# A change to a kernel

A Trainium2 kernel in Tile. Each change is traced through the code before it is run; then its result is given, and at the end why.

## The inputs

From the reference program:

~~~python
D_MODEL = 2048
BATCH = 1
SEQ = 256
DEPTH = 1
CHUNK = 64
D_MIX = D_MODEL
D_MLSTM = D_MIX // 2
MLSTM_HEADS = 4
MLSTM_HEAD_DIM = D_MLSTM // MLSTM_HEADS
D_RGLRU = D_MIX - D_MLSTM
RG_BLOCKS = 8
RG_BLOCK_DIM = D_RGLRU // RG_BLOCKS
CONV_WIDTH = 4
RG_C = 8.0
D_FF = 5632
FFN_WEIGHT = 0.5
ALPHA = float((2 * DEPTH) ** 0.25)
BETA = float((8 * DEPTH) ** -0.25)
LN_EPS = 1e-5
N_SUBLAYERS = 3
IN_COLS = 4 * D_MLSTM + 2 * MLSTM_HEADS + 2 * D_RGLRU
kernel_name = "hybrid_mlstm_rglru_macaron_block"
_drawn_inputs = setup_inputs
def setup_inputs(seed: int = 0) -> dict:
    key = jax.random.key(seed)
    ks = jax.random.split(key, 24)
    nrm = jax.random.normal
    f32 = jnp.float32
    x = nrm(ks[0], (BATCH, SEQ, D_MODEL), f32)
    c = nrm(ks[1], (BATCH, D_MODEL), f32)
    w_ada = nrm(ks[2], (DEPTH, D_MODEL, N_SUBLAYERS * 3 * D_MODEL), f32) * D_MODEL ** -0.5
    b_ada = 0.01 * nrm(ks[3], (DEPTH, N_SUBLAYERS * 3 * D_MODEL), f32)
    ffn1_w13 = nrm(ks[4], (DEPTH, D_MODEL, 2 * D_FF), f32) * D_MODEL ** -0.5
    ffn1_w2 = nrm(ks[5], (DEPTH, D_FF, D_MODEL), f32) * (D_FF ** -0.5 * BETA)
    w_in = nrm(ks[6], (DEPTH, D_MODEL, IN_COLS), f32) * D_MODEL ** -0.5
    f_start = 4 * D_MLSTM + MLSTM_HEADS
    b_in = 0.01 * nrm(ks[7], (DEPTH, IN_COLS), f32)
    b_in = b_in.at[:, f_start:f_start + MLSTM_HEADS].add(
        jnp.linspace(3.0, 6.0, MLSTM_HEADS, dtype=f32))
    mlstm_norm_g = 1.0 + 0.02 * nrm(ks[8], (DEPTH, MLSTM_HEADS, MLSTM_HEAD_DIM), f32)
    rg_conv_w = nrm(ks[9], (DEPTH, CONV_WIDTH, D_RGLRU), f32) * CONV_WIDTH ** -0.5
    rg_conv_b = 0.01 * nrm(ks[10], (DEPTH, D_RGLRU), f32)
    rg_wa = nrm(ks[11], (DEPTH, RG_BLOCKS, RG_BLOCK_DIM, RG_BLOCK_DIM), f32) * RG_BLOCK_DIM ** -0.5
    rg_ba = 0.01 * nrm(ks[12], (DEPTH, D_RGLRU), f32)
    rg_wx = nrm(ks[13], (DEPTH, RG_BLOCKS, RG_BLOCK_DIM, RG_BLOCK_DIM), f32) * RG_BLOCK_DIM ** -0.5
    rg_bx = 0.01 * nrm(ks[14], (DEPTH, D_RGLRU), f32)
    a_pow = jax.random.uniform(ks[15], (DEPTH, D_RGLRU), f32, 0.9, 0.999)
    p = a_pow ** (1.0 / RG_C)
    rg_lambda = jnp.log(p) - jnp.log1p(-p)
    w_out = nrm(ks[16], (DEPTH, D_MIX, D_MODEL), f32) * (D_MIX ** -0.5 * BETA)
    ffn2_w13 = nrm(ks[17], (DEPTH, D_MODEL, 2 * D_FF), f32) * D_MODEL ** -0.5
    ffn2_w2 = nrm(ks[18], (DEPTH, D_FF, D_MODEL), f32) * (D_FF ** -0.5 * BETA)
    ln_g = 1.0 + 0.02 * nrm(ks[19], (DEPTH, N_SUBLAYERS, D_MODEL), f32)
    ln_b = 0.01 * nrm(ks[20], (DEPTH, N_SUBLAYERS, D_MODEL), f32)
    return {"x": x, "c": c, "w_ada": w_ada, "b_ada": b_ada,
            "ffn1_w13": ffn1_w13, "ffn1_w2": ffn1_w2,
            "w_in": w_in, "b_in": b_in, "mlstm_norm_g": mlstm_norm_g,
            "rg_conv_w": rg_conv_w, "rg_conv_b": rg_conv_b,
            "rg_wa": rg_wa, "rg_ba": rg_ba, "rg_wx": rg_wx, "rg_bx": rg_bx,
            "rg_lambda": rg_lambda, "w_out": w_out,
            "ffn2_w13": ffn2_w13, "ffn2_w2": ffn2_w2,
            "ln_g": ln_g, "ln_b": ln_b}
def setup_inputs(seed=0):
    import zlib
    import numpy as np
    out = dict(_drawn_inputs(seed))
    spreads = {}
    factors = {'b_ada': 4.294,
     'mlstm_norm_g': 8.0,
     'rg_conv_b': 8.0,
     'rg_ba': 8.0,
     'rg_bx': 8.0,
     'ln_b': 2.912}
    for name, (base, spread) in spreads.items():
        noise = np.random.default_rng([zlib.crc32(name.encode()), seed]).standard_normal(out[name].shape)
        drawn = base * np.exp(spread * noise) if base else spread * noise
        out[name] = __import__('jax').numpy.asarray(drawn.astype(out[name].dtype))
    for name, factor in factors.items():
        out[name] = (out[name] * factor).astype(out[name].dtype)
    return out
~~~

## The kernel

This version passes the check below. Parts that the changes do not touch are left out, as marked.

~~~python
from contextlib import ExitStack, contextmanager
from itertools import chain
import numpy as np
import concourse.bass as bass
import concourse.tile as tile
from concourse import mybir
from concourse._compat import with_exitstack
from concourse.masks import make_identity
F32 = mybir.dt.float32
F32R = mybir.dt.float32r
AF = mybir.ActivationFunctionType
ALU = mybir.AluOpType
P = 128
D = 2048
S = 256
KT = D // P
NT = S // P
# ... lines 18 to 22 left out
RG_C = 8.0
ALPHA = float(2.0 ** 0.25)
EPS = 1e-5
GRP = 8
STAGES = (3, 4, 4, 5)
RAMP = 24
KEPT = 3
EARLY = ((0, 0), (0, 1), (1, 0), (1, 1))
RAMP_RATE = (1.0, 0.8, 1.0, 0.6)
FFN1_RATE = 0.88
MIX_RATE = 0.5
FFN2_RATE = (0.8, 0.3)
SLOT = 2176
DOUBLE = ()
BY_DMA = ()
class Held:
    def __init__(self, tile):
        self.tile = tile
    def __getitem__(self, key):
        if isinstance(self.tile, list):
            p, t, c = key
            return self.tile[t][p, c]
        return self.tile[key]
@with_exitstack
def block_kernel(ctx: ExitStack, tc: tile.TileContext, a: dict, out: bass.AP):
    nc = tc.nc
    cst = ctx.enter_context(tc.tile_pool(name="cst", bufs=1))
    big = ctx.enter_context(tc.tile_pool(name="big", bufs=1))
    wp = ctx.enter_context(tc.tile_pool(name="wp", bufs=1))
    psp = ctx.enter_context(tc.tile_pool(name="psp", bufs=8, space=bass.MemoryType.PSUM))
    sm = ctx.enter_context(tc.tile_pool(name="sm", bufs=4))
    ph = ctx.enter_context(tc.tile_pool(name="ph", bufs=1))
    def slot(name, dtype=F32):
        return ph.tile([P, SLOT], dtype, tag="slot", bufs=6, name=name)
    def spare():
        return [slot(w, F32R)[:, 0:2048] for w in ("sh", "sl")]
# ... lines 59 to 64 stand in the diff
        if wide[0] and n_raw[0] % 3 == 0:
            return slot(name)[:, 0:D]
        return wp.tile([P, 2048], F32, tag="raw", bufs=4, name=name)
    credit = [0.0, 0.0]
# ... lines 69 to 75 stand in the diff
        raw, name, into = tile
        hi, lo = into() if into else [wp.tile([P, 2048], F32R, tag=w, bufs=3, name=w[0] + name) for w in ("hi", "lo")]
        step = 512 if fine[0] else 2048
        cols = [slice(c, c + step) for c in range(0, 2048, step)]
        for w in cols:
            act.copy(cut(hi, w), like(raw[:, w], hi))
        for w in cols:
            low.tensor_sub(cut(lo, w), like(raw[:, w], lo), cut(hi, w).bitcast(F32))
        return hi, lo
    def load_w(src, name, into=None):
        return split(load(src, name, into), nc.scalar, nc.vector)
    def cut(t, w):
        return t[:, w] if len(t.shape) == 2 else t[:, w.start // P:w.stop // P, :]
    def like(ap, t):
        return ap if len(t.shape) == 2 else ap.rearrange("p (a b) -> p a b", b=P)
    class Pinned:
        def __init__(self, engine):
            self.engine = engine
            self.last = None
        def __getattr__(self, op):
            def issue(*args, **kw):
                self.last = getattr(self.engine, op)(*args, **kw)
                tc.keep_in_program_order(self.last)
                return self.last
            return issue
    V, A, G, T, Q = (Pinned(e) for e in (nc.vector, nc.scalar, nc.gpsimd, nc.tensor, nc.sync))
    def queue():
        return Q if wide[0] else nc.sync
    @contextmanager
    def behind():
        with ExitStack() as stack:
            for e in (V, A, G):
                stack.enter_context(tc.issue_after(e.last.ins))
            yield
    ident = cst.tile([P, P], F32, name="ident")
    make_identity(nc, ident)
    mhalf = cst.tile([P, 1], F32, name="mhalf")
    nc.gpsimd.memset(mhalf, -0.5)
    def rows_of(ps, col):
        for k in range(4):
            T.matmul(ps[:, k * P:(k + 1) * P], col[:, k:k + 1].to_broadcast([P, P]), ident, start=True, stop=True)
    def idle(ps, n):
        for _ in range(n):
            T.matmul(ps[:, 0:P], ident, ident, start=True, stop=True)
    def row_tile(name):
        return big.tile([P, D], F32, tag="row", bufs=2, name=name)
    scb = row_tile("scb")
    sc = cst.tile([P, KT], F32, name="sc")
    nc.scalar.dma_start(sc, a["c"])
    nc.scalar.activation(sc, sc, AF.Silu)
    c_rows = [bank(f"pc{n}") for n in range(4)]
    idle(c_rows[3], 9)
    for n in range(4):
        rows_of(c_rows[n], sc[:, 4 * n:4 * n + 4])
    def tokens(name):
        return big.tile([P, NT, D], F32, tag="x", name=name)
    x = Held(tokens("x0"))
    u2 = big.tile([P, KT, 2, S], F32R, name="u2")
    uh, ul = u2[:, :, 0, :], u2[:, :, 1, :]
    badac = cst.tile([P, 3, 3, KT], F32, name="badac")
    adac = cst.tile([P, 3, 3, KT], F32, name="adac")
    modc = adac[:, :, 0:2, :]
    gate = Held(row_tile("gate0"))
    dr = ctx.enter_context(tc.tile_pool(name="dr", bufs=1, space=bass.MemoryType.DRAM))
    rowd = dr.tile([KT, P], F32, name="rowd")
    xd = dr.tile([P, NT, D], F32, name="xd")
    todo = list(enumerate(_ada_tiles()))
    def ada_tile(vec=nc.vector, parts=1, raw=None):
        i, (s, j, kt) = todo.pop(0)
        raw = raw_tile(f"ada{i}") if raw is None else raw
        base = badac[:, s, j, kt:kt + 1]
        cs = [slice(n * D // parts, (n + 1) * D // parts) for n in range(parts)]
        for c in cs:
            queue().dma_start(raw[:, c], a["w_ada"][i][:, c])
        for n, c in enumerate(cs):
            to = adac[:, s, j, kt:kt + 1] if n == parts - 1 else sc[:, n:n + 1]
            vec.tensor_tensor_reduce(raw[:, c], raw[:, c], scb[:, c], 1.0, base, ALU.mult, ALU.add, to)
            base = to
    def ada_until(s, j, kt):
        while any(key == (s, j, kt) for _, key in todo):
            ada_tile(V if wide[0] else nc.vector)
    def tick():
        credit[0] += credit[1]
        while todo and credit[0] >= 1.0:
            credit[0] -= 1.0
            ada_tile(V if wide[0] else nc.vector)
    def gate_rows(s, weight):
        ps = bank(f"adag{s}")
        nc.tensor.transpose(ps[0:KT, 0:P], adac[:, s, 2, :], ident)
        row = sm.tile([KT, P], F32, tag="grow", bufs=1, name=f"grow{s}")
        nc.scalar.mul(row, ps[0:KT, 0:P], weight)
        nc.gpsimd.dma_start(rowd, row)
        if s == 2:
            gate.tile = row_tile("gate2")
        nc.gpsimd.dma_start(gate[:, :], rowd.rearrange("a b -> (a b)").rearrange("(o n) -> o n", o=1).to_broadcast([P, D]))
    def rstd_of(var, name):
        v = sm.tile([P, 1], F32, tag="ve", name="ve" + name)
        nc.gpsimd.tensor_scalar_add(v, var, EPS)
        r = sm.tile([P, 1], F32, tag="rs", name="rs" + name)
        nc.gpsimd.tensor_tensor(r, v, mhalf, op=ALU.pow)
        return r
    def modulate(s, ns, k0, k, act=nc.scalar, vec=nc.vector, kept=None):
        for kt in range(k0, k0 + k, 2):
            w = min(2, k0 + k - kt)
            ps = bank(f"tu{s}_{kt}")
            for j in range(w):
                for t in range(NT):
                    nc.tensor.transpose(ps[:, j * S + t * P:j * S + (t + 1) * P],
                                        ns[t][:, (kt + j) * P:(kt + j + 1) * P], ident)
            u = sm.tile([P, 2, S], F32, tag="u", bufs=2, name=f"u{s}_{kt}")
            if kept is not None:
                kept.extend(u[:, j, :] for j in range(w))
# ... lines 188 to 192 left out
            end = vec.tensor_sub(ul[:, kt:kt + w, :], u[:, 0:w, :], uh[:, kt:kt + w, :].bitcast(F32))
        return cast, end
    def ln_rows(s):
        gb = []
        for w in ("ln_g", "ln_b"):
            r = raw_tile(f"{w}{s}")
            nc.sync.dma_start(r, a[w][s:s + 1, :].to_broadcast([P, D]))
            gb.append(r)
# ... lines 201 to 209 left out
    def mov_t(ps, hl, acth, actl, k0, t, first, last, pe=nc.tensor, **kw):
        hi, lo = hl
        tk = slice(t * P, (t + 1) * P)
        for j in range(4):
# ... lines 214 to 217 left out
            end = pe.matmul(o, actl[:, k0 + j, tk], cut(hi, w), start=False, stop=last and j == 3, **kw)
        return end
    def mov_u(ps, hl, k, t, first, last, between=lambda: None, both=True):
# ... lines 221 to 228 left out
        if both:
            mov_low(ps, hl, k, t, last)
    def mov_low(ps, hl, k, t, last=False):
        o = like(ps, hl[0])
        for j in range(4):
            w = slice(j * 512, (j + 1) * 512)
            T.matmul(o, ul[:, 4 * k + j, t * P:(t + 1) * P], cut(hl[0], w), start=False, stop=last and j == 3)
    def mov_w(pss, hl, acth, actl, k0, first, last, pe=nc.tensor):
        for t in range(NT):
            end = mov_t(pss[t], hl, acth, actl, k0, t, first, last, pe)
        return end
# ... lines 240 to 243 left out
    def residual(s, t, n, y, sts, add=None):
# ... lines 245 to 247 left out
        (add or (nc.gpsimd if sts else nc.vector)).tensor_add(x[:, t, c], x[:, t, c], g)
# ... lines 249 to 253 left out
    def rstd_in_order(var, nm, sign=1.0):
        v = sm.tile([P, 1], F32, tag="ve", name="ve" + nm)
        G.tensor_scalar(v, var, sign, EPS, op0=ALU.mult, op1=ALU.add)
# ... lines 257 to 259 left out
    def boundary(s, ps, hls, order, mm, sts, following, gated=False):
        cs = [slice(c, c + 512) for c in range(0, D, 512)]
# ... lines 262 to 271 left out
        def products(t):
            for n in order[t]:
                if (t, n) not in ps:
                    ps[t, n] = bank(f"tl{s}{t}{n}")
                end = mm(ps[t, n], t, n)
            return end
        def take(t, n):
            gy = ps[t, n]
            if not gated:
                gy = sm.tile([P, 512], F32, tag="gy", bufs=2, name=f"gy{s}{t}{n}")
                V.tensor_mul(gy, ps[t, n], gate[:, cs[n]])
                yield
            V.tensor_add(x[:, t, cs[n]], x[:, t, cs[n]], gy)
            yield
            V.bn_stats(sts[t][:, n, :], x[:, t, cs[n]])
            yield
        def norm(t, early={}):
            mv = sm.tile([P, 2], F32, tag="mv", name=f"mvp{s}{t}")
            V.bn_aggr(mv, sts[t].rearrange("p a b -> p (a b)"))
# ... lines 291 to 299 left out
            for n, c in enumerate(cs):
                if n in early:
                    continue
                V.scalar_tensor_tensor(x[:, t, c], x[:, t, c], mv[:, 0:1], g[:, c], op0=ALU.subtract, op1=ALU.mult)
                yield
            for n in sorted(range(4), key=lambda n: n in early):
                c = cs[n]
                if following:
                    V.scalar_tensor_tensor(x[:, t, c], x[:, t, c], r, b[:, c], op0=ALU.mult, op1=ALU.add,
                                           accum_out=sq[:, 0, n:n + 1])
                    junk = sm.tile([P, 512], F32, tag="gy" if t else "u", bufs=2, name=f"junk{s}{t}{n}")
                    A.activation(junk, x[:, t, c], AF.Square, bias=sbs, scale=D ** -0.5,
                                 accum_out=sq[:, 1, n:n + 1])
                else:
                    V.scalar_tensor_tensor(x[:, t, c], early.get(n, x[:, t, c]), r, b[:, c], op0=ALU.mult, op1=ALU.add)
                    nc.sync.dma_start(out[t * P:(t + 1) * P, c], x[:, t, c])
                yield
            if following:
                tot = tots[t] = sm.tile([P, 4], F32, tag="tot", bufs=2, name=f"tot{s}{t}")
                V.tensor_reduce(tot[:, 0:2], sq, op=ALU.add, axis=mybir.AxisListType.X)
                V.tensor_scalar(tot[:, 2:3], tot[:, 0:1], 1.0 / D, sb, op0=ALU.mult, op1=ALU.add)
                V.scalar_tensor_tensor(tot[:, 3:4], tot[:, 2:3], tot[:, 2:3], tot[:, 1:2], op0=ALU.mult,
# ... lines 322 to 327 left out
                yield
        def n_of(t, n, k, on_vector):
            m, r, nb = mrb[t]
            if on_vector:
                V.tensor_scalar(n[:, cs[k]], x[:, t, cs[k]], m, r, op0=ALU.add, op1=ALU.mult)
            else:
                A.activation(n[:, cs[k]], x[:, t, cs[k]], AF.Identity, bias=nb, scale=r)
        def turned(t, n, k):
            pt = bank(f"tu{s}{t}_{k}")
# ... lines 337 to 339 left out
        def u_of(t, pt, k, u=None, js=range(4)):
            if u is None:
                u = sm.tile([P, 4, P], F32, tag="u", bufs=2, name=f"u{s}{t}_{k}")
# ... lines 343 to 346 left out
        def u_high(t, u, k, on_vector=False):
            to = uh[:, 4 * k:4 * k + 4, t * P:(t + 1) * P]
            if on_vector:
                V.tensor_copy(to, u)
            else:
                A.copy(to, u)
        def u_low(t, u, k):
            tk = slice(t * P, (t + 1) * P)
            V.tensor_sub(ul[:, 4 * k:4 * k + 4, tk], u, uh[:, 4 * k:4 * k + 4, tk].bitcast(F32))
        def whole_t(ps, raw, u, j, first, last):
            T.matmul(ps, u[:, j, :], raw[:, cs[j]], start=first, stop=last)
        def place(name):
            return [wp.tile([P, 2048], F32R, tag=w, bufs=3, name=w[0] + name) for w in ("hi", "lo")]
        def high(raw, hl, i0=0, i1=4):
            for c in cs[i0:i1]:
                A.copy(cut(hl[0], c), like(raw[:, c], hl[0]))
        def low(raw, hl):
            for c in cs:
                V.tensor_sub(cut(hl[1], c), like(raw[:, c], hl[1]), cut(hl[0], c).bitcast(F32))
        def warm(ps, col):
            T.matmul(ps, col.to_broadcast([P, P]), gate[:, 0:512], start=True, stop=True)
        def takes(t, ns):
            for n in ns:
                yield from take(t, n)
        def run(steps, m=100):
            for _ in range(m):
                if next(steps, steps) is steps:
                    return
        mrb, sums, tots = {}, {}, {}
        if not following:
            early = {n: bank(f"tz{s}{n}") for n in (0, 1)}
            for n in early:
                V.tensor_mul(x[:, 1, cs[n]], x[:, 1, cs[n]], g[:, cs[n]])
        products(0)
        for k in ready:
            fw[k] = split(fw[k], nc.scalar, V)
        run(takes(0, order[0]))
        end = products(1)
        if not following:
            run(norm(0))
            with tc.issue_after(end.ins):
# ... lines 388 to 393 left out
        A.mul(sb, sb, -1.0 / D)
        A.mul(sbs, sb, D ** -0.5)
# ... lines 396 to 410 left out
        n0 = slot(f"n{s}0")[:, 0:D]
        n1 = slot(f"n{s}1")[:, 0:D]
        raws = {k: slot(f"f{nm}{k}")[:, 0:D] for k in fill}
# ... lines 414 to 429 left out
        for j in range(4):
            u_of(0, pt[0], 0, us[0], (j,))
            V.tensor_copy(uh[:, j, 0:P], us[0][:, j, :])
# ... lines 433 to 437 left out
        for k in (1, 2, 3):
            us[k] = u_of(0, pt[k], k, un.get(k))
# ... lines 440 to 459 left out
        for i, (ps, raw, k, j, first, last) in enumerate(whole):
# ... lines 461 to 463 left out
            for n in {turn_at: (0,), turn_at + 1: (1, 3)}.get(i, ()):
                turn(1, n1, n)
            whole_t(ps, raw, un[k], j, first, last)
# ... lines 467 to 501 left out
        nxt.append(([ps0, ps1], nps, more_hl, raws))
    def met(passed, src, nm):
        _, ps, hl, raws = passed
        pss = [ps, bank(f"{nm}b1")]
        alone = [k for k in range(4) if k not in raws]
        for k in range(4):
            if k:
                hl = split((raws[k], f"{nm}b{k}", None), nc.scalar, nc.vector) if k in raws else load_w(src[k], f"{nm}b{k}")
# ... lines 510 to 515 left out
    def ffn(s, w13, w2, start, following):
        yacc = [slot(f"yacc{t}")[:, 0:D] for t in range(NT)]
        groups = [list(range(g, min(g + GRP, NFF))) for g in range(0, NFF, GRP)]
        hts = {}
        to_turn = []
# ... lines 521 to 524 left out
        def new_h(gi):
            hts[gi] = [slot(f"{w}{gi}", F32R)[:, 0:GRP * S].rearrange("p (a b) -> p a b", a=GRP) for w in ("hth", "htl")]
        def rows_block(b):
            i = 8 * (b - b0)
            pg = [bank(f"fg{s}{b}{t}") for t in range(NT)]
            for k in range(4):
                end = mov_w(pg, load_w(w13[i + k], f"fg{s}_{b}{k}"), uh, ul, k * 4, k == 0, k == 3)
                if k in (1, 2):
                    turn_one(end)
            pv = [bank(f"fv{s}{b}{t}") for t in range(NT)]
            for k in range(4):
                mov_w(pv, load_w(w13[i + 4 + k], f"fv{s}_{b}{k}"), uh, ul, k * 4, k == 0, k == 3)
# ... lines 537 to 540 left out
        def swiglu(b, t, g, v):
            sg = sm.tile([P, 512], F32, tag="u", bufs=2, name=f"sg{s}{b}{t}")
            nc.scalar.activation(sg, g, AF.Silu)
            nc.vector.tensor_mul(sg, sg, v)
            to_turn.append((b, t, sg))
        def turn_one(end):
            if not to_turn:
                return
            b, t, sg = to_turn.pop(0)
# ... lines 550 to 553 left out
            with tc.issue_after(end.ins):
# ... lines 555 to 561 left out
        room = [r[:, 512 * i:512 * (i + 1)] for r in (*yacc, gate, x[:, 0, :], x[:, 1, :]) for i in range(4)]
        part = {}
        for b in range(RAMP // 4):
            if b != KEPT:
                for p in range(2):
                    part[b, p] = [room.pop(0) for _ in range(NT)]
        def ramp(ns):
            kept = {}
            n_w = k0 = 0
            made = ()
            ns, turned, spent, rest = ns()
            for st, k in enumerate(STAGES):
                credit[:] = 0.0, RAMP_RATE[st]
                first, last = st == 0, st == len(STAGES) - 1
                if last:
# ... lines 577 to 580 left out
                def tile_of(i):
                    if i not in hls:
                        hls[i] = split(load(a["w13_r"][n_w + i], f"ra{n_w + i}"),
                                       A if first else nc.scalar, V if wide[0] else nc.vector)
                    return hls[i]
                def banks(b, p):
# ... lines 587 to 590 left out
                    return [bank(f"r{'gv'[p]}{st}_{b}{t}") for t in range(NT)]
                def products(b, p, pss, j0, j1, pe=nc.tensor):
                    order = [(t, j) for t in range(NT) for j in range(j0, j1)]
                    for t, j in order if b or p else sorted(order, key=lambda tj: tj[1]):
# ... lines 595 to 599 left out
                        end = j == k - 1 and (last or b != KEPT)
                        pe.matmul(pss[t], uh[:, k0 + j, tk], hi[:, w], start=go, stop=False)
                        pe.matmul(pss[t], uh[:, k0 + j, tk], lo[:, w], start=False, stop=False)
                        mm = pe.matmul(pss[t], ul[:, k0 + j, tk], hi[:, w], start=False, stop=end)
                    return mm
                if first:
                    credit[1] = 0.0
                    ada_tile(V, 2)
                    ada_tile(V, 2)
                    free = slot("ada3")[:, 0:D]
                    raws = [raw_tile("rra0"), slot("rra1")[:, 0:D], free]
# ... lines 611 to 619 left out
                    def cast_u(kt):
                        u = us[kt // 2][:, kt % 2, :]
                        A.copy(uh[:, kt, :], u)
                        V.tensor_sub(ul[:, kt, :], u, uh[:, kt, :].bitcast(F32))
                    def whole(b, p, j):
                        i = 2 * b + p
                        for t in range(NT):
                            end = T.matmul(held[b, p][t], us[j // 2][:, j % 2, t * P:(t + 1) * P],
                                           raws[j][:, i * 512:(i + 1) * 512], start=j == 0, stop=j == k - 1)
                        return end
# ... lines 630 to 638 left out
                    for kt, spot in ((1, free), (2, None)):
                        ada_tile(V, 2)
                        ada_tile(V, 2, spot)
# ... lines 642 to 644 left out
                        for g in EARLY:
                            end = whole(*g, kt)
                    credit[:] = -RAMP_RATE[0], RAMP_RATE[0]
                    wide[0] = True
                    tile_of(3)
                for b in range(RAMP // 4):
                    for p in range(2):
                        if b == RAMP // 4 - 1 and p == (k > 2) and not last:
# ... lines 653 to 657 left out
                            if not first:
                                ahead = split(ahead, nc.scalar, V if wide[0] else nc.vector)
                            ada_until(0, 1, k1 + STAGES[st + 1] - 1)
                            modulate(0, ns, k1, 2, vec=V if wide[0] else nc.vector, kept=unsplit)
                            made = modulate(0, ns, k1 + 2, STAGES[st + 1] - 2, vec=V if wide[0] else nc.vector, kept=unsplit)
                        if (b, p) in held:
                            pss = held[b, p]
                        else:
                            pss = banks(b, p)
                            with ExitStack() as stack:
                                for m in made if b < 2 else ():
                                    stack.enter_context(tc.issue_after(m.ins))
                                if st == 1 and (b, p) == (0, 0):
                                    for j in range(k):
                                        for t in range(NT):
                                            end = nc.tensor.matmul(
                                                pss[t], unsplit[j][:, t * P:(t + 1) * P],
                                                ahead[0][:, j * 512:(j + 1) * 512], start=j == 0, stop=j == k - 1)
                                else:
                                    end = products(b, p, pss, 0, k)
                                for i in range(k if first else 0, 0 if last else min(3 * k, ((2 * b + p + 3) * k + 3) // 4)):
                                    tile_of(i)
                        if b != KEPT:
                            for t in range(NT):
                                if first:
                                    A.copy(part[b, p][t], pss[t])
                                else:
                                    (nc.vector if last else V).tensor_add(part[b, p][t], part[b, p][t], pss[t])
                        if first and b < 2 and p:
                            tile_of(4 + b)
                        turn_one(end)
                    if last and b < 4:
# ... lines 690 to 694 left out
        def g1(gi):
            grp = groups[gi]
            if gi == 2:
# ... lines 698 to 701 left out
                to_make.extend((b, t, part[b, 0][t], part[b, 1][t]) for b in (4, 5) for t in range(NT))
# ... lines 703 to 711 left out
        def g2(gi):
            grp = groups[gi]
            hth, htl = hts[gi]
            nk = len(grp) // 4
            for n in range(4):
                c = slice(n * 512, (n + 1) * 512)
                pss = [bank(f"py{gi}_{n}_{t}") for t in range(NT)]
                for k in range(nk):
                    kg = grp[0] // 4 + k
                    end = mov_w(pss, load_w(w2[kg * 4 + n], f"w2{s}_{kg}_{n}"), hth, htl, k * 4,
                                k == 0, k == nk - 1)
                    if n or k:
                        turn_one(end)
                for t in range(NT):
                    if gi == 0:
                        evac.append(nc.scalar.copy(yacc[t][:, c], pss[t]))
                    else:
                        nc.vector.tensor_add(yacc[t][:, c], yacc[t][:, c], pss[t])
        ps_last = {}
        def g2_kept(gi):
            hth, htl = hts[gi]
            for t in range(NT):
                for n in range(4):
                    ps_last[t, n] = bank(f"tl{s}{t}{n}")
            for n in range(4):
                for k in range(2):
                    hl = load_w(w2[(2 * gi + k) * 4 + n], f"w2{s}_{2 * gi + k}_{n}")
                    for t in range(NT):
                        end = mov_t(ps_last[t, n], hl, hth, htl, k * 4, t, k == 0, False)
                    if n or k:
                        turn_one(end)
        ramp(start)
        credit[:] = 0.0, FFN1_RATE
        g2(0)
        for gi in range(2, len(groups)):
            g1(gi)
            if gi == len(groups) - 2:
                ada_until(s, 2, KT - 1)
# ... lines 750 to 755 stand in the diff
                if gi == len(groups) - 2:
                    for t in range(NT):
                        for n in range(4):
                            residual(s, t, n, yacc[t][:, n * 512:(n + 1) * 512], None)
        ada_until(s + 1, 1, KT - 1)
        hth, htl = hts[len(groups) - 1]
        credit[:] = 0.0, 0.0
        fine[0] = True
        hls = [load_w(w2[(NFF // 4 - 1) * 4 + n], f"w2{s}l{n}", (spare, half(0), half(1), None)[n]) for n in range(4)]
        boundary(s, ps_last, hls, ((0, 1, 2, 3), (3, 0, 1, 2)),
# ... lines 766 to 772 stand in the diff
            sg = sm.tile([P, 512], F32, tag="u", bufs=2, name=f"sg{s}{b}{t}")
            nc.scalar.activation(sg, g, AF.Silu)
            nc.vector.tensor_mul(sg, sg, v)
            to_turn.append((b, t, sg))
        def turn_one(end):
            if not to_turn:
                return
            b, t, sg = to_turn.pop(0)
            if b not in hts:
                h = slot(f"ht{b}", F32R)[:, 0:2048].rearrange("p (w a b) -> p w a b", w=2, a=4)
                hts[b] = h[:, 0], h[:, 1]
            hth, htl = hts[b]
            tk = slice(t * P, (t + 1) * P)
            ps = bank(f"th{b}{t}")
            with tc.issue_after(end.ins):
                for j in range(4):
                    nc.tensor.transpose(ps[:, j * P:(j + 1) * P], sg[:, j * P:(j + 1) * P], ident)
            ps = ps.rearrange("p (a b) -> p a b", a=4)
            nc.scalar.copy(hth[:, :, tk], ps)
            nc.vector.tensor_sub(htl[:, :, tk], ps, hth[:, :, tk].bitcast(F32))
        def rows_block(b, passed=None):
            i = 8 * b
            if passed:
                pg, pv = passed[0], met(passed, w13[4:8], f"fv{s}")
            else:
                pg = [bank(f"fg{s}{b}{t}") for t in range(NT)]
                for k in range(4):
                    end = mov_w(pg, load_w(w13[i + k], f"fg{s}_{b}{k}"), uh, ul, k * 4, k == 0, k == 3)
                    if k in (1, 2):
                        turn_one(end)
                pv = [bank(f"fv{s}{b}{t}") for t in range(NT)]
                for k in range(4):
                    mov_w(pv, load_w(w13[i + 4 + k], f"fv{s}_{b}{k}"), uh, ul, k * 4, k == 0, k == 3)
            for t in range(NT):
                swiglu(b, t, pg[t], pv[t])
        def sums(q, to):
            f = raw_tile(f"sums{q}").rearrange("p (a b) -> p a b", b=P)
            for t in range(NT):
                tk, k = slice(t * P, (t + 1) * P), slice(8 * q, 8 * q + 8)
                nc.vector.tensor_add(f[:, 8 * t:8 * t + 8, :], uh[:, k, tk].bitcast(F32), ul[:, k, tk].bitcast(F32))
            a11, a12, a21, a22 = (f[:, 4 * i:4 * i + 4, :] for i in range(4))
            nc.vector.tensor_sub(a22, a21, a22)
            nc.vector.tensor_sub(a21, a21, a11)
            nc.vector.tensor_sub(a11, a22, a11)
            nc.vector.tensor_add(a12, a12, a11)
            hi, lo = to()
            nc.scalar.copy(hi, f)
            nc.vector.tensor_sub(lo, f, hi.bitcast(F32))
            return hi, lo
        def in_x():
            both = big.tile([P, 2, KT, P], F32R, tag="x", name="ws0")
            return both[:, 0], both[:, 1]
        def in_slot():
            return [t.rearrange("p (a b) -> p a b", b=P) for t in (
                slot("ws1", F32R)[:, 0:2048], big.tile([P, D], F32R, tag="row", bufs=2, name="ws1l"))]
        def yx_tile(kgs, n, k, pss, first, last):
# ... lines 829 to 844 stand in the diff
            dma = b in BY_DMA
            W, vec = {}, nc.vector
            f, ps = {}, {}
            done = {}
            def part(bk, hl, h, k0, t, first, last, again=False):
                return mov_t(bk, hl, *h, k0, t, first, last, T, skip_group_check=again)
            def fresh(q, k, row=False):
                n = f"fw{s}_{b}{2 * q + k}"
                return load(w13[i + 2 * q + k], n, None, row_tile(n) if row else None)
            def halves(tile, w=""):
                return split((tile[0], tile[1] + w, None), nc.scalar, nc.vector)
            def seen(key, tag, bk, q):
                if q == 0:
                    f[key] = sm.tile([P, 512], F32, tag=tag, bufs=2, name=f"f{key}{s}{b}")
                    nc.scalar.copy(f[key], bk)
                else:
                    vec.tensor_add(f[key], f[key], bk)
            def at(key):
# ... lines 863 to 871 stand in the diff
            u = uh, ul
            vs = []
            for w in plan:
                q = done.get(w, 0)
                done[w] = q + 1
                ku = 8 * q
                if w == "P1":
                    W["a", q] = fresh(q, 0, q == 0)
                    if q:
                        del ps["1"]
                    end = part(at("1"), halves(W["a", q]), u, ku, 0, True, True)
                    seen("1", "u", at("1"), q)
                elif w == "P5":
                    W["c", q] = fresh(q, 4, not DOUBLE and 4 <= b < n_b - 1)
                    a, c = W["a", q], W["c", q]
                    vec.tensor_sub(a[0], c[0], a[0])
                    hl = halves(a, "p")
                    if dma:
                        nc.gpsimd.dma_start(c[0], w13[i + 2 * q + 5], accum_op=ALU.add)
                    normal("5", hl, ws[q], 12, 0)
                    if q == quads - 1:
# ... lines 893 to 898 stand in the diff
                    if dma:
                        nc.gpsimd.dma_start(a[0], w13[i + 2 * q + 1], accum_op=ALU.add)
# ... lines 901 to 906 stand in the diff
                        normal("3", halves(d), ws[q], 4, 0)
                        if q:
# ... lines 909 to 915 stand in the diff
                    seen("3", "u", at("1"), q)
                    if q:
                        vec.tensor_add(f["5"], f["5"], f["3"])
                elif w == "P2":
# ... lines 920 to 925 stand in the diff
                elif w == "G":
                    hl = load_w(w13[i + 2 + q], f"fw{s}_{b}{2 + q}")
                    for t in range(NT):
                        normal("24"[t], hl, u, 8 + 4 * q, t)
                elif w == "V":
                    vs = [load_w(w13[i + 6 + k], f"fw{s}_{b}{6 + k}") for k in range(2)]
# ... lines 932 to 953 stand in the diff
        nc.gpsimd.dma_start(xd, x.tile)
        rows_block(1)
        credit[1] = FFN2_RATE[1]
# ... lines 957 to 965 stand in the diff
                    ws.append(sums(1, in_slot))
            if b in DOUBLE:
                fast_block(b, ws, x_tiles(kgs, (0, 1, 2)), D6)
                fast_block(b + 1, ws[:1], x_tiles(kgs, (3,)), S2)
            else:
                fast_block(b, ws[:1], x_tiles(kgs, (0, 1)), S4)
                fast_block(b + 1, ws[:1], x_tiles(kgs, (2, 3)), S4)
        gate_rows(s, 0.5)
        for t in range(NT):
            for n in range(4):
                c = slice(n * 512, (n + 1) * 512)
                nc.vector.tensor_mul(yacc[t][:, c], yacc[t][:, c], gate[:, c])
            nc.gpsimd.dma_start(yacc[t], xd[:, t, :], accum_op=ALU.add)
        x.tile = yacc
        pss, hls = {}, {}
        kgs = tuple(range(n_b - 3, n_b))
        def begun():
            pss[0] = [bank(f"tl{s}{t}0") for t in range(NT)]
            for k in range(2):
                yield yx_tile(kgs, 0, k, pss[0], not k, False)
        fast_block(n_b - 1, ws[:1], begun(), S2)
        def gated(k, into=None):
            tile = load(w2[kgs[k] * 4 + 3], f"w2{s}l{k}", into)
            for c in range(0, D, 512):
                nc.vector.tensor_mul(tile[0][:, c:c + 512], tile[0][:, c:c + 512], gate[:, 1536:])
            hls[k] = split(tile, nc.scalar, nc.vector)
        for i, (n, k) in enumerate(((1, 0), (1, 1), (0, 2), (1, 2), (2, 0), (2, 1), (2, 2))):
            if not k:
                pss[n] = [bank(f"tl{s}{t}{n}") for t in range(NT)]
            end = mov_w(pss[n], load_w(w2[kgs[k] * 4 + n], f"w2{s}_{kgs[k]}_{n}"), *hts[kgs[k]], 0, not k, k == 2)
            turn_one(end)
            if i in (0, 3):
                gated(1 + i // 3, half(i // 3))
            if k == 2:
                for t in range(NT):
                    residual(s, t, n, pss[n][t], sts, nc.vector)
        fine[0] = True
        gated(0)
        def last(ps, t, n):
            for i in range(3):
                end = mov_t(ps, hls[i], *hts[kgs[i]], 0, t, i == 0, i == 2)
            return end
        boundary(s, {}, hls, ((3,), (3,)), last, sts, None, True)
    def log1p_exp_neg(dst, src, z, q):
# ... lines 1010 to 1016 left out
        for k in (15, 13, 11, 9, 7, 5, 3):
            nc.vector.scalar_tensor_tensor(dst, dst, 1.0 / k, q, op0=ALU.add, op1=ALU.mult)
        nc.vector.scalar_tensor_tensor(dst, dst, 1.0, z, op0=ALU.add, op1=ALU.mult)
# ... lines 1020 to 1031 left out
    def mixer(following):
# ... lines 1033 to 1039 left out
        def proj(i0, n, dst, after=None):
# ... lines 1041 to 1051 left out
        for n in range(2):
            c = slice(n * 512, (n + 1) * 512)
            w = [a["w_vo"][8 + n * 4 + k] for k in range(4)]
            if n == 0:
                passed = nxt.pop()
                pss = passed[0]
                credit[:] = -2.0, MIX_RATE
                og = slot("og")[:, 0:2048].rearrange("p (t d) -> p t d", t=NT)
# ... lines 1060 to 1068 left out
        ggt = slot("gg")
# ... lines 1070 to 1078 left out
        misc = slot("misc")
# ... lines 1080 to 1086 left out
        def gates():
# ... lines 1088 to 1093 left out
            nc.vector.tensor_tensor_scan(fc, ones, lf, 0.0, op0=ALU.mult, op1=ALU.add)
# ... lines 1095 to 1105 left out
        xrt = slot("xr")
        xr = xrt[:, 0:8 * (S + 3)].rearrange("p (a b) -> p a b", a=8)
        xc, ii, rr, gg = v8(slot("xc")), v8(slot("ii")), v8(xrt), v8(ggt)
        hr = xc
        def conv():
            for n in range(8):
                nc.vector.tensor_scalar(xc[:, n, :], xr[:, n, 0:S], rgp[:, 0, n:n + 1], rgp[:, 4, n:n + 1],
                                        op0=ALU.mult, op1=ALU.add)
                for tap in range(1, CW):
                    nc.vector.scalar_tensor_tensor(xc[:, n, :], xr[:, n, tap:tap + S], rgp[:, tap, n:n + 1],
                                                   xc[:, n, :], op0=ALU.mult, op1=ALU.add)
        def rg_gates():
            wax = raw_tile("wax").rearrange("p (a b) -> p a b", a=16)
# ... lines 1119 to 1125 left out
        def recurrence():
            for n in range(0, 8, 2):
# ... lines 1128 to 1134 left out
                nc.vector.scalar_tensor_tensor(xc[:, b, :], sq, 1.0, xc[:, b, :], op0=ALU.add, op1=ALU.mult)
# ... lines 1136 to 1138 left out
            nc.vector.tensor_tensor_scan(hr.rearrange("p a b -> p (a b)"), rr.rearrange("p a b -> p (a b)"),
                                         ii.rearrange("p a b -> p (a b)"), 0.0, op0=ALU.mult, op1=ALU.add)
        def rg_out():
            for n in range(0, 8, 2):
# ... lines 1143 to 1145 left out
                nc.vector.tensor_scalar(t2, t2, 0.044715, 1.0, op0=ALU.mult, op1=ALU.add)
                nc.vector.tensor_mul(t2, t2, gg[:, b, :])
                nc.scalar.activation(t2, t2, AF.Tanh, scale=float(np.sqrt(2.0 / np.pi)))
                nc.vector.scalar_tensor_tensor(t2, t2, 1.0, gg[:, b, :], op0=ALU.add, op1=ALU.mult)
# ... lines 1150 to 1158 left out
        rh, rl = v8(slot("rh", F32R)), v8(slot("rl", F32R))
# ... lines 1160 to 1162 left out
        v = slot("v")[:, 0:NT * H * (DH + 1)].rearrange("p (t h d) -> p t h d", t=NT, h=H)
# ... lines 1164 to 1174 left out
        kt_ = v8(slot("k"))
        proj(17, 8, kt_)
        gate_cols()
        def head(h, qt_):
# ... lines 1179 to 1181 left out
            nc.vector.scalar_tensor_tensor(dw[:, 0:S], pm[:, :S], gcol[:, h:h + 1], msk,
                                           op0=ALU.add, op1=ALU.min)
            nc.vector.scalar_tensor_tensor(dw[:, S:S + P], pm[:, P:S], gcol[:, 4 + h:5 + h], msk[:, 0:P],
                                           op0=ALU.add, op1=ALU.min)
# ... lines 1186 to 1227 left out
        pss = {}
        def out_tile(n, k, first, last):
# ... lines 1230 to 1232 left out
            mov_w(pss[n], load_w(a["w_out"][k * 4 + n], f"wo{n}{k}"), ah, al, k % 2 * 4, first, last)
            if last:
# ... lines 1235 to 1258 left out
        credit[:] = 0.0, 0.0
        for i, k in enumerate((2, 3, 0, 1)):
# ... lines 1261 to 1263 left out
        hls = {k: load_w(a["w_out"][k * 4 + 3], f"wo3{k}", {1: rows(8), 3: spare}.get(k)) for k in order[0]}
        def last(ps, t, n):
            for i, k in enumerate(order[t]):
                ah, al = (uh, ul) if k < 2 else (rh, rl)
                mov_t(ps, hls[k], ah, al, k % 2 * 4, t, i == 0, i == 3)
        boundary(s, {}, hls, ((3,), (3,)), last, sts, following)
    def start():
        for t in range(NT):
            for c in range(0, D, 1024):
                nc.sync.dma_start(x[:, t, c:c + 1024], a["x"][t * P:(t + 1) * P, c:c + 1024])
        nc.scalar.dma_start(badac.rearrange("p a b c -> p (a b c)"), a["b_ada"])
        n0 = [slot(f"n0{t}")[:, 0:D] for t in range(NT)]
# ... lines 1276 to 1283 left out
        for t in range(NT):
            st = sm.tile([P, 4, 6], F32, tag="st", name=f"stx{t}")
            for n in range(4):
                V.bn_stats(st[:, n, :], x[:, t, n * 512:(n + 1) * 512])
            mv = sm.tile([P, 2], F32, tag="mv", name=f"mvx{t}")
            V.bn_aggr(mv, st.rearrange("p a b -> p (a b)"))
            r = rstd_of(mv[:, 1:2], f"x{t}")
            nb = sm.tile([P, 1], F32, tag="nb", name=f"nbx{t}")
            if t == 0:
                V.tensor_scalar_add(badac[:, :, 1, :], badac[:, :, 1, :], 1.0)
# ... lines 1294 to 1297 left out
            mom.append((r, nb))
# ... lines 1299 to 1305 left out
        def rest():
            c = slice(STAGES[0] * P, D)
# ... lines 1308 to 1330 left out
def _layout(x, c, w_ada, b_ada, ffn1_w13, ffn1_w2, w_in, b_in, mlstm_norm_g, rg_conv_w, rg_conv_b, rg_wa, rg_ba,
# ... lines 1332 to 1335 left out
    w = w_ada[0].reshape(D, 3, 3, KT, P).transpose(1, 2, 3, 4, 0)
    o["w_ada"] = np.stack([w[t] for t in _ada_tiles()])
    o["b_ada"] = _chan(b_ada[0])
    for i, (w13, w2) in enumerate(((ffn1_w13, ffn1_w2), (ffn2_w13, ffn2_w2)), 1):
# ... lines 1340 to 1345 left out
    for k in STAGES:
# ... lines 1347 to 1349 left out
        tiles.append(t.reshape(P, -1, 2048).transpose(1, 0, 2))
# ... lines 1351 to 1353 left out
    wif = np.zeros((D, P), w.dtype)
# ... lines 1355 to 1374 left out
def kernel(**inputs):
# ... lines 1376 to 1381 left out
    o = nc.dram_tensor("out_dram", (S, D), F32, kind="ExternalOutput").ap()
# ... lines 1383 to 1385 left out
    return np.asarray(r.results[0]["out_dram"]).reshape(1, S, D)
~~~

## The check

Each version is built for the chip and then run in the instruction-level simulator with its race detector on. The run must end, and the outputs must be finite and agree with the reference within bounds. A version can fail by a data race, a semaphore race, a deadlock, NaN or inf, wrong values, a read of memory that it has not written, or a refusal by the build. The simulator fills memory that was never written with NaN and refuses most reads of bytes that still belong to an earlier tile. Tile gives a tile its slot at its first write; tiles of one tag take their slots in the order in which the code first writes them, while other ready work may be reordered; a deadlock over slots is found when the kernel is built.

## Change 1, to the kernel above

~~~diff
--- before.py
+++ after.py
@@ -59,6 +59,7 @@
     def bank(name):
         return psp.tile([P, 512], F32, tag="ps", name=name)
     wide = [False]
+    extra = [False]
     n_raw = [1]
     def raw_tile(name):
         n_raw[0] += wide[0]
@@ -69,7 +70,8 @@
     fine = [False]
     def load(src, name, into=None, raw=None):
         tick()
-        raw = raw or raw_tile("r" + name)
+        if raw is None:
+            raw = slot(f"r{name}")[:, 0:D] if extra[0] else raw_tile("r" + name)
         queue().dma_start(raw, src)
         return raw, name, into
     def split(tile, act, low):
@@ -750,6 +752,7 @@
                 gate_rows(s, 0.5)
                 credit[0] -= 2.0
             if gi == len(groups) - 1:
+                credit[:] = 0.0, 0.0
                 g2_kept(gi - 1)
             else:
                 g2(gi - 1)
@@ -766,7 +769,7 @@
                  lambda ps, t, n: mov_t(ps, hls[n], hth, htl, 0, t, False, True), sts, following)
     def last_ffn(s, w13, w2):
         n_b = NFF // 4
-        yacc = [slot(f"yacc{t}")[:, 0:D] for t in range(NT)]
+        yacc = []
         sts = new_stats(s)
         hts, to_turn = {}, []
         def swiglu(b, t, g, v):
@@ -829,16 +832,19 @@
             hth, htl = hts[kgs[k]]
             return mov_w(pss, load_w(w2[kgs[k] * 4 + n], f"w2{s}_{kgs[k]}_{n}"), hth, htl, 0, first, last, T)
         def x_tiles(kgs, ns):
+            if not yacc:
+                yacc.extend(slot(f"yacc{t}")[:, 0:D] for t in range(NT))
             for n in ns:
                 pss = [bank(f"py{kgs[0]}_{n}_{t}") for t in range(NT)]
-                for k in range(2):
-                    yield yx_tile(kgs, n, k, pss, not k, k == 1)
+                yield yx_tile(kgs, n, 0, pss, True, False)
+                end = yx_tile(kgs, n, 1, pss, False, True)
                 c = slice(n * 512, (n + 1) * 512)
                 for t in range(NT):
                     if kgs[0] == 0:
                         nc.scalar.copy(yacc[t][:, c], pss[t])
                     else:
                         nc.vector.tensor_add(yacc[t][:, c], yacc[t][:, c], pss[t])
+                yield end
         def fast_block(b, ws, xs, plan):
             i = 8 * b
             quads = len(ws)
@@ -863,9 +869,9 @@
                 if key not in ps:
                     ps[key] = bank(f"f{key}{b}")
                 return ps[key]
-            n_at, count = {}, {}
+            n_at, made = {}, set()
             single = quads == 1
-            uses = {"2": quads + 2 * single, "4": quads + 2 * single, "5": quads, "3": quads}
+            uses = {"2": quads + 2 * single, "4": quads + 2 * single, "5": quads, "3": quads, "P3": quads, "P7": quads}
             def normal(key, hl, h, k0, t):
                 n_at[key] = n_at.get(key, 0) + 1
                 return part(at(key), hl, h, k0, t, n_at[key] == 1, n_at[key] == uses[key])
@@ -893,6 +899,7 @@
                         f["5"] = sm.tile([P, 512], F32, tag="gy", bufs=2, name=f"f5{s}{b}")
                         nc.scalar.copy(f["5"], at("5"))
                 elif w == "P6":
+                    a = W["a", q]
                     d = W["d", q] = fresh(q, 5, q == 1)
                     vec.scalar_tensor_tensor(a[0], a[0], -1.0, d[0], op0=ALU.mult, op1=ALU.subtract)
                     hl = halves(a, "q")
@@ -901,6 +908,7 @@
                     part(at("1"), hl, ws[q], 0, 0, False, True, True)
                     seen("2", "gy", at("1"), q)
                 elif w == "P3":
+                    d = W["d", q]
                     if single:
                         part(at("5"), halves(d), ws[q], 4, 0, False, False, True)
                     else:
@@ -909,7 +917,7 @@
                             vec.tensor_add(f["2"], f["2"], f["5"])
                             vec.tensor_add(f["2"], f["2"], at("3"))
                 elif w == "P7":
-                    c = W["c", q]
+                    c, d = W["c", q], W["d", q]
                     if not dma:
                         vec.tensor_add(c[0], c[0], d[0])
                     part(at("1"), halves(c, "q"), ws[q], 8, 0, False, True, True)
@@ -920,6 +928,7 @@
                     W["b", q] = fresh(q, 1)
                     normal("2", halves(W["b", q]), u, ku + 4, 0)
                 elif w == "P4":
+                    a = W["a", q]
                     if not dma:
                         vec.tensor_add(a[0], a[0], W["b", q][0])
                     normal("4", halves(a, "r"), u, ku + 4, 1)
@@ -932,22 +941,23 @@
                     for t in range(NT):
                         for k in range(2):
                             part(at("51"[t]), vs[k], u, 8 + 4 * k, t, False, k == 1, True)
-                    vec.tensor_add(f["2"], f["2"], at("5"))
-                    vec.tensor_add(f["5"], f["5"], at("1"))
                 elif w == "X":
                     end = next(xs)
                 elif w == "t":
                     turn_one(end)
-                for key, to in (("2", "1"), ("4", "3")):
-                    if n_at.get(key) == uses[key] and key not in count and to in f and done.get("P7", 0) == quads:
-                        count[key] = 1
-                        vec.tensor_add(f[to], f[to], at(key))
-                        nc.scalar.activation(f[to], f[to], AF.Silu)
-            for _ in xs:
-                assert False
-            for t, (h, v) in enumerate((("1", "2"), ("3", "5"))):
-                vec.tensor_mul(f[h], f[h], f[v])
-                to_turn.append((b, t, f[h]))
+                if single and w == "V":
+                    vec.tensor_add(f["2"], f["2"], at("5"))
+                    vec.tensor_add(f["5"], f["5"], at("1"))
+                for t, (key, g, v, last) in enumerate((("2", "1", "2", "P3"), ("4", "3", "5", "P7"))):
+                    if key not in made and n_at.get(key) == uses[key] and done.get(("P1", "P7")[t]) == quads:
+                        made.add(key)
+                        vec.tensor_add(f[g], f[g], at(key))
+                        nc.scalar.activation(f[g], f[g], AF.Silu)
+                    if key in made and t not in made and done.get("V" if single else last) == uses[last]:
+                        made.add(t)
+                        vec.tensor_mul(f[g], f[g], f[v])
+                        to_turn.append((b, t, f[g]))
+        extra[0] = True
         credit[:] = 0.0, FFN2_RATE[0]
         rows_block(0, nxt.pop())
         scale_x()
@@ -957,9 +967,11 @@
         ws = [sums(0, in_x)]
         S4 = "P1 t X t P5 X P6 P3 X P7 P2 G P4 G X V".split()
         S2 = "P1 t G t P5 X P6 P3 G P7 P2 X P4 V".split()
-        D6 = "P1 t X t P5 X P6 P3 X P7 P2 P4 P1 X P5 X P6 P3 X P7 P2 P4".split()
+        D6 = "P1 t X t P5 X P6 P3 X P7 P1 P2 X P5 P4 X P6 P3 P2 X P7 P4".split()
         for b in range(2, n_b - 1, 2):
             kgs = (b - 2, b - 1)
+            if b == 2:
+                extra[0] = False
             if b == 4:
                 ada_until(s, 2, KT - 1)
                 if DOUBLE:
~~~

### Trace

1. The diff, hunk by hunk.
- A new Python flag, `extra = [False]`.
- `load`: with `raw is None` it takes either `slot(...)[:, 0:D]` (tag "slot", 6 bufs) when `extra[0]` is set, or `raw_tile`.
- `ffn`: `credit[:] = 0.0, 0.0` before `g2_kept`.
- `last_ffn`: `yacc` starts as an empty list and is filled in `x_tiles`.
- `x_tiles`: the second yield of each n moves behind the evacuation of its two PSUM banks.
- `fast_block`: `count` becomes `made`; `uses` gains "P3" and "P7".
- P6, P3, P7 and P4 fetch `a`, `c`, `d` from `W`.
- The product and `to_turn.append` move into the plan loop, and the exhaustion loop over `xs` goes.
- `extra[0]` is set before `rows_block(0)` and cleared at b == 2; the D6 string is reordered.

2. `load` with a given buffer. `fresh(q, 0, q == 0)` passes `row_tile(n)`, which is not None, so it is kept. `gated` passes only `into`, so `raw` is None, and by then `extra[0]` is False, so `raw_tile` serves it. The slot view is [128, 2048] F32, the same shape as the raw tile. The slot is 2176 wide, so the view stays inside it, and `raw[:, w]` reaches column 2047 at most. The DMA writes all 2048 columns before `split` reads them.

3. Can the extra slot tiles run the six slots out? In `rows_block(0, passed)` the `met` loop holds `raws` for at most k = 0..3. `hl` for k = 0 arrives already split, and a key in `raws` is not loaded, so `raws` and loads together cover k = 1..3. `n0` and `n1` of `boundary` are the only other slot tiles shown still near use. That gives at most 3 + 2 + 1 = 6 live even if `n0` and `n1` had not ended. Whether they are read again is in omitted lines, but their contents go into `uh`, `ul`, from which `last_ffn` works.

4. In `rows_block(1)` there are eight loads. First writes run: load k=0, load k=1, then `ht0` in `turn_one`, then load k=2, and so on. A load tile ends at its own `act.copy` and `tensor_sub`, both earlier in the code than the next load. Live in code order: `ht0` plus one load, so 2 of 6. Each slot wait points to readers earlier in the code. Those readers need the hi/lo pair (3 bufs each), released by earlier matmuls. No cycle closes there.

5. `yacc` timing. The first X of b = 2 fills the list in Python, and its first write is the evacuation `nc.scalar.copy(yacc[t][:, c], pss[t])` in the second X. Before the change the tile object existed earlier, but its slot also came at the first write. Live slots for b = 2, 3: `ht0`, `ht1`, `yacc0`, `yacc1`, `ht2` = 5. For b = 4, 5: `yacc` twice, `ht2`, `ht3`, `ht4` = 5. `extra[0]` is False there, so no load tile joins. After the list is full, `if not yacc` skips. With kgs (0,1) all four n are copied: (0, 1) in b = 2 and (2, 3) in b = 3. So the additions of b = 4 find every column written.

6. Does each plan consume its generator completely? S4 has four X and `x_tiles(kgs, (0, 1))` yields 2 × 2 = 4. The fourth `next` now issues the second matmul pair, evacuates, then yields, so no evacuation is stranded by the removed loop. S2 has two X and `begun()` yields 2, with no evacuation to lose. `end` remains the second matmul. `DOUBLE = ()` keeps D6 unused.

7. Does X read an `ht` that is not yet written? S4 starts "P1 t X t P5 X". At b = 2 the pending entries are (1,0) and (1,1); `ht0` was turned in `rows_block(1)`. The first X reads `hts[0]`. The two t fill both token halves of `hts[1]` before the second X. At b = 4, X reads `hts[2]`, turned in b = 3, and `hts[3]` follows by the two t. Closed by that plan order.

8. The rewritten completion tests with quads = 1. `uses["2"]` = `uses["4"]` = 3. In S4, n_at["2"]: P2 → 1, G → 2, G → 3; n_at["4"]: G → 1, P4 → 2, G → 3. At the second G `done["P1"]` and `done["P7"]` are 1, `f["1"]` and `f["3"]` exist from `seen`, and both sums and Silus are issued once. In S2, "2" reaches 3 at P2, after P7; "4" reaches 3 at P4. The same points satisfied the old P7 test.

9. At V, `done["V"]` is 1 and `uses["P3"]` = `uses["P7"]` = 1. The block `if single and w == "V"` issues `f["2"] += at("5")` and `f["5"] += at("1")` before the products. So `f["1"] * f["2"]` and `f["3"] * f["5"]` read complete sums, and the appends run t = 0 then t = 1. `made` holds strings and integers, which do not clash. No "t" step follows V in the plan, so the next block turns them, or after the last block the closing `w2` loop.

10. Which buffers do the named fetches give? For q = 0: `W["a", 0]` is set at P1, `W["c", 0]` at P5, `W["d", 0]` at P6, and both plans have P1, P5, P6 before P3, P7, P4. They are the same tuples as the earlier locals. P7's `c[0] + d[0]` and P4's `a[0] + W["b", 0][0]` keep their operands, and Tile orders the overwrite of `a[0]` behind P6's split. `W["b", 0]` is set at P2, before P4.

11. PSUM: in S4 the keys "1", "5", "2", "4" take four banks, X takes two and a turn takes one: 7 of 8. Earlier evacuation only shortens the X pair. VectorE and ScalarE reads of banks that TensorE wrote are ordered per bank by Tile. The Trainium skill's PSUM page asks for guarding by bank and quadrant, which one bank per tile satisfies. Start flags are unchanged: G's first product starts "4" in S4, so P4 accumulates on it.

12. Tags "u" and "gy": `f["1"]`, `f["3"]` fill "u". The next P1 copy to `f["1"]` waits for the turn of the old one, whose transpose depends on P1's matmul (`issue_after(end.ins)`), not on the copy. The copy is on unpinned `nc.scalar`, so it holds no pinned queue in front of the turn. This edge set is not altered by issuing the products in the loop.

13. `credit` zeroed before `g2_kept`: its 8 loads issue no ada tile. `ada_until(s + 1, 1, KT - 1)` directly after issues every missing one before `boundary` uses modulation. The gate of s was forced by `ada_until(s, 2, KT - 1)` at the group before. For the mixer's own gate the forcing line is among the omitted ones. In `last_ffn`, b == 4 forces (2, 2). Row tiles: `scb` keeps one of two until then, and P1's row tile uses the other; only b ≥ 4 puts `c` in a row.

14. Weighing: no step reached a fault. The riskiest new access is the load into a slot tile during `rows_block`. It closes on `if b == 2: extra[0] = False` and on each tile's readers standing directly after its load. The remaining doubt is in omitted lines: slots alive at the end of `boundary`, and the mixer's gate columns after fewer early ada tiles. The forecast is that the version passes.

Verdict before the run: it passes the check (chance of passing: 85 in 100).

### Result

The version passed the check. It also gave the right result on a Trainium2 chip.

## Why change 1 passed

A near version read memory that it had not written, or went out of bounds:

~~~text
RuntimeError: Attempt to read data for sbuf tensor ht2_9373 (id: 1079) accessed memory that's potentially conflicting with
  - ada134_8822 (line 56, id: 1007)
~~~

From that version to this one:

~~~diff
--- before.py
+++ after.py
@@ -71,5 +71,6 @@
     def load(src, name, into=None, raw=None):
         tick()
-        raw = raw or raw_tile("r" + name)
+        if raw is None:
+            raw = slot(f"r{name}")[:, 0:D] if extra[0] else raw_tile("r" + name)
         queue().dma_start(raw, src)
         return raw, name, into
@@ -144,6 +145,5 @@
     def ada_tile(vec=nc.vector, parts=1, raw=None):
         i, (s, j, kt) = todo.pop(0)
-        if raw is None:
-            raw = slot(f"ada{i}")[:, 0:D] if extra[0] else raw_tile(f"ada{i}")
+        raw = raw_tile(f"ada{i}") if raw is None else raw
         base = badac[:, s, j, kt:kt + 1]
         cs = [slice(n * D // parts, (n + 1) * D // parts) for n in range(parts)]
@@ -837,6 +837,6 @@
             for n in ns:
                 pss = [bank(f"py{kgs[0]}_{n}_{t}") for t in range(NT)]
-                for k in range(2):
-                    yield yx_tile(kgs, n, k, pss, not k, k == 1)
+                yield yx_tile(kgs, n, 0, pss, True, False)
+                end = yx_tile(kgs, n, 1, pss, False, True)
                 c = slice(n * 512, (n + 1) * 512)
                 for t in range(NT):
@@ -845,4 +845,5 @@
                     else:
                         nc.vector.tensor_add(yacc[t][:, c], yacc[t][:, c], pss[t])
+                yield end
         def fast_block(b, ws, xs, plan):
             i = 8 * b
@@ -953,6 +954,6 @@
                         vec.tensor_add(f[g], f[g], at(key))
                         nc.scalar.activation(f[g], f[g], AF.Silu)
-                    if key in made and v not in made and done.get("V" if single else last) == uses[last]:
-                        made.add(v)
+                    if key in made and t not in made and done.get("V" if single else last) == uses[last]:
+                        made.add(t)
                         vec.tensor_mul(f[g], f[g], f[v])
                         to_turn.append((b, t, f[g]))
~~~

The easiest place to break is the new bookkeeping inside the plan loop. `made` holds bank keys and product marks together. In the tuple ("2", "1", "2", "P3") the bank key and the name `v` are both "2". The near version tested `v not in made` after `made.add(key)` had inserted "2", so the product for t = 0 and its `to_turn.append` were skipped in every fast block. For t = 1 the key is "4" and `v` is "5", so that half was turned.

`ht0` and `ht1` come from `rows_block` and `swiglu`, so they were whole. `ht2`, the first from a fast block, lacked its t = 0 half. The first X of b = 4 reads it through `mov_w`. The near version also put ada tiles in slots, so those unwritten bytes still belonged to ada134. This is the pair the message names; the instruction behind the read is likely that matmul.

This version marks with `t`, an integer that no key equals, so both halves are appended.

A second risk is closed too. With the exhaustion loop gone, a generator that yields before evacuating would lose the last n's copies. Here the evacuation precedes `yield end`. The near version had that order wrong as well, but its message does not show this.

The rule on bytes of an earlier tile comes from the stated check and the message.

The trace in hindsight. The forecast was right. Step 9 decided it: "`made` holds strings and integers, which do not clash" is exactly what the near version lacked. Step 6 closed the generator's last evacuation.

Step 3 is false in saying `n0` and `n1` are "the only other slot tiles shown still near use": the mixer's last products also read `rh`, `rl` and the `spare` pair `sh`, `sl`, all of tag "slot". Its total of 6 therefore proves nothing; part of that stretch is left out.

The build settles the slot doubt of steps 3 and 14. The values settle the doubt of step 13 about fewer early ada tiles, whose forcing line is left out. The chip result was right as well.

To carry over. When completion tests move into a loop and share one set, list every value added to it and check that no product mark equals a bank key. When a loop that exhausts a generator is removed, check that no evacuation stands after the last yield consumed.
